# A change to a kernel

A Trainium2 kernel in Tile. Each change is traced through the code before it is run; then its result is given, and at the end why.

## The inputs

From the reference program:

~~~python
D_MODEL = 2048
BATCH = 1
SEQ = 512
DEPTH = 1
PLE_DIM = 256
HEAD_DIM = 128
ATTN_HEADS = 8
RET_HEADS = 8
ATTN_WIDTH = ATTN_HEADS * HEAD_DIM
RET_WIDTH = RET_HEADS * HEAD_DIM
MIX_WIDTH = ATTN_WIDTH + RET_WIDTH
IN_COLS = 3 * ATTN_WIDTH + 4 * RET_WIDTH
D_FF = -(-(8 * D_MODEL) // (3 * 256)) * 256
MOBA_BLOCK = 256
MOBA_TOPK = 3
MOBA_Q_CHUNK = 32
RET_CHUNK = 128
ROPE_THETA = 10000.0
RMS_EPS = 1e-6
NEG_INF = -1e30
kernel_name = "hymba_moba_retnet_hybrid_layer"
_drawn_inputs = setup_inputs
def setup_inputs(seed: int = 0) -> dict:
    key = jax.random.key(seed)
    ks = jax.random.split(key, 20)
    f32 = jnp.float32
    nrm = lambda k, shape, fan: jax.random.normal(k, shape, f32) * (fan ** -0.5)
    gain = lambda k, shape: 1.0 + 0.05 * jax.random.normal(k, shape, f32)
    return {
        "x": jax.random.normal(ks[0], (BATCH, SEQ, D_MODEL), f32),
        "p": jax.random.normal(ks[1], (DEPTH, BATCH, SEQ, PLE_DIM), f32),
        "g_mix": gain(ks[2], (DEPTH, D_MODEL)),
        "w_in": nrm(ks[3], (DEPTH, D_MODEL, IN_COLS), D_MODEL),
        "q_norm": gain(ks[4], (DEPTH, HEAD_DIM)),
        "k_norm": gain(ks[5], (DEPTH, HEAD_DIM)),
        "g_ret": gain(ks[6], (DEPTH, RET_WIDTH)),
        "w_o": nrm(ks[7], (DEPTH, MIX_WIDTH, D_MODEL), MIX_WIDTH),
        "g_ffn": gain(ks[8], (DEPTH, D_MODEL)),
        "w_gate": nrm(ks[9], (DEPTH, D_MODEL, D_FF), D_MODEL),
        "w_up": nrm(ks[10], (DEPTH, D_MODEL, D_FF), D_MODEL),
        "w_down": nrm(ks[11], (DEPTH, D_FF, D_MODEL), D_FF),
        "g_ple": gain(ks[12], (DEPTH, D_MODEL)),
        "w_ple_gate": nrm(ks[13], (DEPTH, D_MODEL, D_MODEL), D_MODEL),
        "b_ple_gate": 0.01 * jax.random.normal(ks[14], (DEPTH, D_MODEL), f32),
        "w_ple_proj": nrm(ks[15], (DEPTH, PLE_DIM, D_MODEL), PLE_DIM),
    }
def setup_inputs(seed=0):
    import zlib
    import numpy as np
    out = dict(_drawn_inputs(seed))
    spreads = {}
    factors = {'q_norm': 8.0, 'k_norm': 8.0, 'g_ret': 2.746, 'g_ple': 23.881, 'b_ple_gate': 200.0}
    for name, (base, spread) in spreads.items():
        noise = np.random.default_rng([zlib.crc32(name.encode()), seed]).standard_normal(out[name].shape)
        drawn = base * np.exp(spread * noise) if base else spread * noise
        out[name] = __import__('jax').numpy.asarray(drawn.astype(out[name].dtype))
    for name, factor in factors.items():
        out[name] = (out[name] * factor).astype(out[name].dtype)
    return out
~~~

## The kernel

This version passes the check below. Parts that the changes do not touch are left out, as marked.

~~~python
import math
from contextlib import ExitStack
import numpy as np
import concourse.bass as bass
import concourse.tile as tile
from concourse import mybir
from concourse._compat import with_exitstack
F32 = mybir.dt.float32
F32R = mybir.dt.float32r
BF16 = mybir.dt.bfloat16
AF = mybir.ActivationFunctionType
ALU = mybir.AluOpType
AX = mybir.AxisListType
P = 128
T = 512
D = 2048
NB = T // P
NC = D // P
NS = D // 512
HD = 128
NPAIR = 4
DFF = 5632
FS = DFF // 512
EPS = 1e-6
NEG = -1e30
SCALE = 1.0 / math.sqrt(HD)
@with_exitstack
def layer_kernel(ctx, tc, x, xT, pT, g_mix, wqk, w_vg, qk_norm, g_ret, w_ow, g_ffn,
# ... lines 29 to 31 left out
    PSUM = bass.MemoryType.PSUM
    def pool(name, bufs=1, side="left", **kw):
        return tc.tile_pool(name=name, bufs=bufs, side=side, reuse_waits="tile", **kw)
    consts = ctx.enter_context(tc.tile_pool(name="consts", bufs=1))
    stat = ctx.enter_context(tc.tile_pool(name="stat", bufs=4))
    rawq = ctx.enter_context(tc.tile_pool(name="rawq", bufs=4))
    wq = ctx.enter_context(tc.tile_pool(name="wq", bufs=3))
    tp_p = ctx.enter_context(tc.tile_pool(name="tp_p", bufs=2, space=PSUM))
    dram = ctx.enter_context(tc.tile_pool(name="dram", bufs=1, space=bass.MemoryType.DRAM))
    def split(H, L, src, scale=None):
        if scale is None:
            nc.scalar.activation(H, src, AF.Copy)
            nc.vector.tensor_tensor(L, src, H.bitcast(F32), op=ALU.subtract)
        else:
            nc.scalar.activation(H, src, AF.Copy, scale=scale)
            nc.vector.scalar_tensor_tensor(L, src, scale, H.bitcast(F32),
                                           op0=ALU.mult, op1=ALU.subtract)
    in_order = [False]
    def matmul(*args, **kw):
        ins = nc.tensor.matmul(*args, **kw)
        if in_order[0]:
            tc.keep_in_program_order(ins)
    def transpose(o, a):
        ins = nc.tensor.transpose(o, a, ident)
        if in_order[0]:
            tc.keep_in_program_order(ins)
    def mm3(o, aH, aL, bH, bL, start, stop, goes_on=False):
        matmul(o, aH, bH, start=start, stop=False, skip_group_check=goes_on)
        matmul(o, aH, bL, start=False, stop=False, skip_group_check=goes_on)
        matmul(o, aL, bH, start=False, stop=stop, skip_group_check=goes_on)
    def sub(o, a, b):
        nc.vector.tensor_tensor(o, a, b, op=ALU.subtract)
    def plus(o, a, b):
        nc.vector.tensor_tensor(o, a, b, op=ALU.add)
    def power(dst, src, n):
        nc.gpsimd.tensor_tensor(dst, src, neghalf[:, :1].to_broadcast([P, n]), op=ALU.pow)
    def rstd_of(ssq, r):
        nc.vector.tensor_reduce(r, ssq, axis=AX.X, op=ALU.add)
        nc.vector.tensor_scalar(r, r, 1.0 / D, EPS, op0=ALU.mult, op1=ALU.add)
        power(r, r, NB)
    def over_partitions(r):
        tp = tp_p.tile([P, T], F32, name="tp", tag="tp")
        for b in range(NB):
            transpose(tp[:, b * P:(b + 1) * P], r[:, b:b + 1].to_broadcast([P, P]))
        return tp
    ident = consts.tile([P, P], F32)
    neghalf = consts.tile([P, 1], F32)
    gm = consts.tile([P, NC], F32)
    gf = consts.tile([P, NC], F32)
    gp = consts.tile([P, NC], F32)
    gr = consts.tile([P, 8], F32)
    nc.vector.memset(neghalf, -0.5)
    nc.scalar.dma_start(gm, g_mix)
    ssq = [stat.tile([P, NB, NS], F32, name=f"ssq{i}", bufs=1) for i in range(3)]
    rstd = [stat.tile([P, NB], F32, name=f"rstd{i}", bufs=1) for i in range(3)]
    ORDER = ["1", "5", "6", "3", "7", "2", "4"]
    def kept(name, n):
        return {p: dram.tile([P, n + 2 if p == "4" and n == 4 else n, 2, 256], F32R, name=f"{name}_{p}")
                for p in ORDER}
    KG = [8, 8, 6]
# ... lines 92 to 95 left out
    xd = [[dram.tile([P, NS, T], F32, name=f"x{i}_{b}") for b in range(NB)] for i in range(4)]
    ppd = [dram.tile([P, NS, T], F32, name=f"pp_{b}") for b in range(NB)]
    vd = [dram.tile([P, NB, 2, 1024], F32R, name=f"v_{i}") for i in range(2)]
    sgd = dram.tile([P, NB, 1024], F32, name="sg")
    BANK = {"1": "X", "5": "Z", "6": "Y", "3": "Z", "7": "Y", "2": "X", "4": "Y"}
    OPENS = "1564"
    SOURCE = {"1": "11", "5": "11", "6": "11", "3": "22", "7": "12", "2": "21", "4": "11"}
    QUARTER = {"3": (0, 1), "7": (1, 1), "2": (0, 0), "4": (1, 0)}
# ... lines 104 to 106 left out
    pools = {}
    def later(n, fn):
        due.setdefault(now[0] + n, []).append(fn)
    def run(before=lambda i: None):
        i = -3
        while i < len(steps) or due:
            now[0] = i
            before(i)
            for n, act in ((2, "extract"), (3, "add"), (0, "multiply")):
                if 0 <= i + n < len(steps):
                    g, p, u = steps[i + n]
                    getattr(g, act)(p, u)
            for fn in due.pop(i, []):
                fn()
            i += 1
        steps.clear()
    def ev_tile(tag, bufs=2, shape=(P, T), name=None, dt=F32):
        return pools["ev"].tile(list(shape), dt, name=name or tag, tag=tag, bufs=bufs)
    def factors(a0, a1, sink):
        lo, hi = slice(0, 256), slice(256, 512)
        t = [ev_tile("t", 2, (P, 2, 256)) for _ in range(2)]
        s1, s2, s3, s4 = t[0][:, 0], t[0][:, 1], t[1][:, 0], t[1][:, 1]
        made = {"1": a0[:, lo], "5": s1, "6": s2, "3": s4, "7": s3, "2": a1[:, lo], "4": a1[:, hi]}
        first = {"5": lambda: sub(s1, a0[:, hi], a1[:, hi]), "6": lambda: sub(s2, a0[:, lo], s1),
                 "3": lambda: sub(s4, a1[:, lo], s2), "7": lambda: sub(s3, a1[:, hi], s2)}
        for p in ORDER:
            if p in first:
                first[p]()
            H, L, end = sink(p)
            split(H, L, made[p])
            end()
    def into(tiles, k):
        return lambda p: (tiles[p][:, k, 0, :], tiles[p][:, k, 1, :], lambda: None)
    def spill(where, k, wait=1):
        def sink(p):
            o = ev_tile("o", 4, (P, 2, 256), dt=F32R)
            store = lambda: nc.sync.dma_start(where[p][:, k].bitcast(F32), o.bitcast(F32))
            return o[:, 0, :], o[:, 1, :], lambda: later(wait, store) if wait else store()
        return sink
    def factor_tile(p):
        return pools.get("s" + p, pools["s"]).tile(
            [P, 8, 2, 256], F32R, name="s" + p, tag="s" + p)
    def reload(tiles, where, n, wait={}):
        def go(p):
            tiles[p] = factor_tile(p)
            nc.sync.dma_start(tiles[p][:, :n].bitcast(F32), where[p][:, :n].bitcast(F32))
            if n == 4 and p == "4":
                nc.sync.dma_start(tiles[p][:, 6:].bitcast(F32), where[p][:, 4:].bitcast(F32))
        return lambda p: later(wait[p], lambda: go(p)) if p in wait else go(p)
    class Group:
        def __init__(self, src, units, tiles, evac, order=None, after=lambda p: None, ready=lambda p, u: None):
            self.src, self.units, self.tiles, self.evac = src, units, tiles, evac
            self.after, self.ready = after, ready
            self.raw, self.bank, self.w, self.next = {}, {}, {}, None
            self.left = {p: len(units) for p in ORDER}
            steps.extend((self, p, u) for p, u in
                         (order or [(p, u) for p in ORDER for u in range(len(units))]))
        def load(self, q, u):
            t = rawq.tile([P, 2, T], F32, name="raw", tag={"11": "l1", "12": "bd"}.get(q, "c"))
            nc.sync.dma_start(t, self.src(int(q[0]) - 1, int(q[1]) - 1, self.units[u]))
            self.raw[q, u] = t
        def load_next(self, q, u):
            if self.next is not None:
                n, m = len(self.units), len(self.next.units)
                for v in [u] + (list(range(n, m)) if u == n - 1 else []):
                    if v < m:
                        self.next.load(q, v)
        def add(self, p, u):
            r = lambda q: self.raw[q, u]
            if p == "5":
                plus(r("11"), r("11"), r("12"))
            elif p == "6":
                plus(r("11"), r("11"), r("22"))
            elif p == "7":
                plus(r("12"), r("12"), r("22"))
                self.load("21", u)
            elif p == "4":
                plus(r("11"), r("11"), r("21"))
                self.load_next("22", u)
        def extract(self, p, u):
            wh = wq.tile([P, 2, T], F32R, name="wh", tag="wh")
            wl = wq.tile([P, 2, T], F32R, name="wl", tag="wl")
            split(wh, wl, self.raw[SOURCE[p], u])
            self.w[p, u] = wh, wl
            if p == "4":
                self.load_next("11", u)
            elif p == "7":
                self.load_next("12", u)
            self.ready(p, u)
        def multiply(self, p, u):
# ... lines 197 to 199 left out
            if first:
                self.bank[k] = [pools.get("chain" + k, pools["chain"]).tile([P, T], F32, name=k + str(b), tag=k + str(b))
# ... lines 202 to 213 left out
    def chained(groups):
        for a, b in zip(groups, groups[1:]):
            a.next = b
        for q in ("11", "12", "22"):
            for u in range(len(groups[0].units)):
                groups[0].load(q, u)
    def evacuate(finish, ahead=None):
        def evac(g, p):
            X, Y, Z = (g.bank.get(k) for k in "XYZ")
            quarter = QUARTER.get(p)
            early = [ahead(*quarter, b) if quarter and ahead else None for b in range(2)]
            def go():
                if p == "1":
                    g.e1 = [ev_tile("e1") for _ in range(2)]
                elif p == "5":
                    g.e5 = [ev_tile("e5") for _ in range(2)]
                elif p == "6":
                    g.v = [ev_tile("v") for _ in range(2)]
                for b in range(2):
                    if p == "1":
                        nc.scalar.activation(g.e1[b], X[b], AF.Copy)
                    elif p == "5":
                        nc.scalar.activation(g.e5[b], Z[b], AF.Copy)
                    elif p == "6":
                        sub(g.v[b], Y[b], g.e1[b])
                    elif p == "3":
                        plus(g.v[b], Z[b], g.v[b])
                        finish(*quarter, b, g.v[b], early[b])
                    elif p == "7":
                        sub(g.e1[b], Y[b], g.e1[b])
                        plus(g.e5[b], g.e5[b], g.e1[b])
                        finish(*quarter, b, g.e5[b], early[b])
                    elif p == "2":
                        finish(*quarter, b, X[b], early[b])
                    elif p == "4":
                        sub(g.e1[b], Y[b], g.e1[b])
                        finish(*quarter, b, g.e1[b], early[b])
            later(1 if p == "5" else 2, go)
        return evac
    def chunk_of(get, k):
        tp = tp_p.tile([P, T], F32, name="tp", tag="tp")
        for b in range(NB):
            transpose(tp[:, b * P:(b + 1) * P], get(b)[:, k * P:(k + 1) * P])
        return tp
    def to_factors(get, k0, sink, gain=None):
        tps = [chunk_of(get, k) for k in (k0, k0 + 1)]
        a1 = ev_tile("A")
        if gain is None:
            nc.scalar.activation(a1, tps[1], AF.Copy)
            factors(tps[0], a1, sink)
        else:
            a0 = ev_tile("A")
            nc.scalar.activation(a0, tps[0], AF.Copy, scale=gain(k0))
            nc.scalar.activation(a1, tps[1], AF.Copy, scale=gain(k0 + 1))
            factors(a0, a1, sink)
    def residual(n, i, units, old, new, turn):
        outs = {}
        def ahead(th, nh, b):
            t = ev_tile("g", 4, name="xin")
            nc.sync.dma_start(t, old(2 * th + b, 2 * n + nh))
            return t
        def finish(th, nh, b, part, t):
            tb = 2 * th + b
            s = 2 * n + nh
            o = t if (th, nh) == (0, 0) else part
            plus(o, part, t)
            later(1, lambda: nc.sync.dma_start(new(tb, s), o))
            if turn is None:
                return
            j, gain, where, tiles = turn
            sq = ev_tile("A", name="sq")
            nc.scalar.activation(sq, o, AF.Square, accum_out=ssq[j][:, tb, s:s + 1])
            outs[tb, nh] = o
            if len([k for k in outs if k[1] == nh]) < NB:
# ... lines 288 to 304 left out
    h = hp.tile([P, NC, 2, T], F32R, name="h", tag="h")
# ... lines 306 to 315 left out
    pools["chain"] = chain_ctx.enter_context(pool("chain", space=PSUM))
    zeros = ev_tile("o", 4, name="zeros", dt=BF16)
    nc.vector.memset(zeros, 0.0)
    warm = ev_tile("v", name="warm")
    nc.scalar.activation(warm[:, :P], zeros[:, :P], AF.Copy)
    idle = tp_p.tile([P, T], F32, name="tp", tag="tp")
    for _ in range(10):
        nc.tensor.matmul(idle, zeros[:, :P], zeros, start=True, stop=True)
    class Plain:
        def __init__(self):
            self.raw, self.w = {}, {}
            steps.extend((self, "q", u) for u in range(NC // 2))
        def load(self, u):
            self.raw[u] = rawq.tile([P, 2, T], F32, name="raw", tag="l1" if u < 4 else "c")
            nc.sync.dma_start(self.raw[u], wqk[0, u])
        def add(self, p, u):
            pass
        def extract(self, p, u):
            self.w[u] = [wq.tile([P, 2, T], F32R, name=n, tag=n) for n in ("wh", "wl")]
            split(*self.w[u], self.raw[u])
        def multiply(self, p, u):
            if u == 0:
                self.acc = [pools["chain"].tile([P, T], F32, name=k, tag=k) for k in ("Y0", "Y1", "Z0", "Z1")]
            wh, wl = self.w.pop(u)
            for b in range(NB):
                at = slice(b * P, (b + 1) * P)
                for c in range(2):
                    k = 2 * u + c
                    mm3(self.acc[b], h[:, k, 0, at], h[:, k, 1, at], wh[:, c, :], wl[:, c, :], k == 0, k == NC - 1)
            if u == NC // 2 - 1:
                later(1, self.evac)
        def evac(self):
            for b in range(NB):
                t = ev_tile("o", 4, name="z0")
                nc.scalar.activation(t, self.acc[b], AF.Copy)
                nc.sync.dma_start(zd[b], t)
    zd = [dram.tile([P, T], F32, name=f"z_{b}") for b in range(NB)]
    first = Plain()
    def h_chunk(k, tag="o", bufs=4):
        t = ev_tile(tag, bufs, name="x")
        nc.sync.dma_start(t, xT[k * P:(k + 1) * P, :])
        nc.scalar.activation(t, t, AF.Copy, scale=gm[:, k:k + 1])
        return t
    def first_factors(k):
        a = [h_chunk(2 * k + c, ("e1", "e5")[c], 2) for c in range(2)]
        lo, hi = slice(0, 256), slice(256, 512)
        t = [ev_tile("v", name="t", shape=(P, 2, 256)) for _ in range(2)]
        s1, s2, s3, s4 = t[0][:, 0], t[0][:, 1], t[1][:, 0], t[1][:, 1]
        sub(s1, a[0][:, hi], a[1][:, hi])
        sub(s2, a[0][:, lo], s1)
        split(s_h["5"][:, k, 0, :], s_h["5"][:, k, 1, :], s1)
        split(s_h["6"][:, k, 0, :], s_h["6"][:, k, 1, :], s2)
        sub(s4, a[1][:, lo], s2)
        sub(s3, a[1][:, hi], s2)
        split(s_h["3"][:, k, 0, :], s_h["3"][:, k, 1, :], s4)
        split(s_h["7"][:, k, 0, :], s_h["7"][:, k, 1, :], s3)
    def values(i):
        def finish(th, nh, b, part, _):
            tb = 2 * th + b
            H = ev_tile("o", 4, name="vH", dt=F32R)
            L = ev_tile("o", 4, name="vL", dt=F32R)
            split(H, L, part, rstd[0][:, tb:tb + 1])
            for k, t in enumerate((H, L)):
                later(1, lambda k=k, t=t: nc.sync.dma_start(
                    vd[i][:, tb, k, nh * T:(nh + 1) * T].bitcast(F32), t.bitcast(F32)))
        return evacuate(finish)
    def gates():
        def finish(th, nh, b, part, _):
            tb = 2 * th + b
            s = ev_tile("o", 4, name="sg") if (th, nh) == (0, 0) else part
            nc.scalar.activation(s, part, AF.Silu, scale=rstd[0][:, tb:tb + 1])
            later(1, lambda: nc.sync.dma_start(sgd[:, tb, nh * T:(nh + 1) * T], s))
        return evacuate(finish)
# ... lines 389 to 392 left out
    nc.sync.dma_start(gf, g_ffn)
    nc.sync.dma_start(gp, g_ple)
    nc.sync.dma_start(gr, g_ret)
    def beside(i):
        if -2 <= i < NC // 2 - 2:
            for k in (2 * i + 4, 2 * i + 5):
                t = h_chunk(k)
                split(h[:, k, 0, :], h[:, k, 1, :], t)
            first.load(i + 2)
        if 4 <= i < 4 + NC // 2:
            first_factors(i - 4)
        for at, q in ((3, "11"), (6, "12"), (8, "22")):
            if at <= i < at + 4:
                groups[0].load(q, i - at)
        if 7 <= i < 23:
            b, s = divmod(i - 7, NS)
            t = ev_tile("o", 4, name="xn")
            nc.sync.dma_start(t, x[b * P:(b + 1) * P, s * T:(s + 1) * T])
            sq = ev_tile("o", 4, name="sq")
            nc.scalar.activation(sq, t, AF.Square, accum_out=ssq[0][:, b, s:s + 1])
        elif i == 23:
            rstd_of(ssq[0], rstd[0])
    run(beside)
    s_ctx.close()
    ev_ctx.close()
    chain_ctx.close()
    mix_ctx = ctx.enter_context(ExitStack())
    ap = mix_ctx.enter_context(pool("ap", side="right"))
    pools["ev"] = ev2 = mix_ctx.enter_context(pool("ev_mix", side="right"))
    acc_ctx = ctx.enter_context(ExitStack())
# ... lines 423 to 427 left out
    pieces = {}
    def at_slot(n, fn):
        pieces.setdefault(slot[0] + n, []).append(fn)
    def tick():
        slot[0] += 1
        for fn in pieces.pop(slot[0], []):
            fn()
    def rp_tile(name, shape=(P, T)):
        return ev2.tile(list(shape), F32, name=name, tag="rp", bufs=4)
    def rm_tile(name, shape=(P, T), dt=F32):
        return ev2.tile(list(shape), dt, name=name, tag="rm", bufs=4)
    hT = [(h[:, k, 0, :], h[:, k, 1, :]) for k in range(NC)]
    tags = ["l1", "bd", "c"]
    stream = [wqk[i, u] for i in range(1, 2 * NPAIR) for u in range(NC // 2)] + [pT] + [w_pp[n] for n in range(NS)]
    ready = []
    def weights():
        while stream and len(ready) < (3 if len(stream) > NS - 1 else 2):
            tags.append(tags.pop(0))
            raw = rawq.tile([P, 2, T], F32, name="raw", tag=tags[0])
            wh = wq.tile([P, 2, T], F32R, name="wh", tag="wh")
            wl = wq.tile([P, 2, T], F32R, name="wl", tag="wl")
            nc.sync.dma_start(raw, stream.pop(0))
            split(wh, wl, raw)
            ready.append((wh, wl))
        return ready.pop(0)
    def projection(rows):
        accs = [acc_p.tile([P, T], F32, name="acc", tag="acc") for _ in range(4)]
        for u in range(NC // 2):
            wh, wl = weights()
            for f in range(4):
                tick()
                at = slice(f * P, (f + 1) * P)
                for c in range(2):
                    k = 2 * u + c
                    H, L = hT[k]
                    if rows:
                        mm3(accs[f], H[:, at], L[:, at], wh[:, c, :], wl[:, c, :], k == 0, k == NC - 1)
                    else:
                        mm3(accs[f], wh[:, c, at], wl[:, c, at], H, L, k == 0, k == NC - 1)
        return accs
    sides = ap.tile([P, 3, P], F32, name="sides", tag="dec")
    mask, gain = sides[:, 0, :], sides[:, 1:, :]
    nc.sync.dma_start(mask, mask_c)
    nc.sync.dma_start(gain, bass.AP(tensor=qk_norm.tensor, offset=qk_norm.offset,
                                    ap=[[0, P], [HD, 2], [1, HD]]))
    nc.vector.tensor_scalar(gain[:, 0, :], gain[:, 0, :], SCALE, None, op0=ALU.mult)
    tab = []
    tabs = [ap.tile([P, 2, NB, HD], F32, name="rope", tag=tag) for tag in ("rope", "rope2")]
    cs, sn = rm_tile("cs", (P, NB, HD)), rm_tile("sn", (P, NB, HD))
    nc.sync.dma_start(cs, rope_c[:, 0])
    nc.sync.dma_start(sn, rope_c[:, 1])
    for s in range(2):
        nc.vector.tensor_tensor(tabs[0][:, s], cs, gain[:, s:s + 1, :].to_broadcast([P, NB, HD]), op=ALU.mult)
        for u in range(2):
            here, there = slice(u * 64, u * 64 + 64), slice(64 - u * 64, 128 - u * 64)
            nc.vector.tensor_tensor(tabs[1][:, s, :, here], sn[:, :, here],
                                    gain[:, s:s + 1, there].to_broadcast([P, NB, 64]), op=ALU.mult)
    rstd1 = rstd[0]
    rstd1sq = stat.tile([P, NB], F32, name="rstd1sq", bufs=1)
    nc.vector.tensor_tensor(rstd1sq, rstd1, rstd1, op=ALU.mult)
    def load_ropeT():
        t = ap.tile([P, 2, T], F32, name="ropeT", tag="rope")
        nc.sync.dma_start(t, ropeT_c)
        bc = rp_tile("bc")
        nc.scalar.activation(bc, over_partitions(rstd1), AF.Copy)
        nc.vector.tensor_tensor(t, t, bc[:, None, :].to_broadcast([P, 2, T]), op=ALU.mult)
        tab.append(t)
    def qk_pair():
        H = ap.tile([P, T], F32R, name="qkH", tag="qkH", bufs=4)
        L = ap.tile([P, T], F32R, name="qkL", tag="qkL", bufs=4)
        return H, L
    def v_of(i):
        v = ap.tile([P, NB, 2, 256], F32R, name="v", tag="v")
        j = i % NPAIR
        for b in range(NB):
            nc.sync.dma_start(v[:, b].bitcast(F32), vd[i // NPAIR][:, b, :, j * 256:(j + 1) * 256].bitcast(F32))
        return v
    def p_tiles():
        PH = ap.tile([P, 1664], F32R, name="PH", tag="PH")
        PL = ap.tile([P, 1664], F32R, name="PL", tag="PL")
        return PH, PL
    def weighted(v, ps, j):
        PH, PL = ps
        hd = slice(j * HD, (j + 1) * HD)
        o = at_p.tile([P, T], F32, name="at", tag="at")
        for kb in range(NB):
            q0 = min(kb, 2) * P
            at = slice(384 * kb + q0, 384 * kb + T)
            mm3(o[:, q0:], v[:, kb, 0, hd], v[:, kb, 1, hd], PH[:, at], PL[:, at], kb == 0, kb == NB - 1)
        return o
    def qk_attn(i):
        made, norms = [], []
        def evac(b, acc):
            z = rp_tile("z", (P, 2, 2, HD))
            m = rm_tile("m", (P, 2, 2, 2, HD // 2))
            a4 = acc.rearrange("p (s h d) -> p s h d", s=2, h=2)
            a5 = acc.rearrange("p (s h u e) -> p s h u e", s=2, h=2, u=2)
            cs, sn = tabs
            nc.vector.tensor_tensor(z, a4, cs[:, :, b, None, :].to_broadcast([P, 2, 2, HD]), op=ALU.mult)
            half = HD // 2
            for u in range(2):
                nc.vector.tensor_tensor(m[:, :, :, u], a5[:, :, :, 1 - u],
                                        sn[:, :, b, None, u * half:(u + 1) * half].to_broadcast([P, 2, 2, half]),
                                        op=ALU.mult)
            ms = stat.tile([P, 4], F32, name="ms")
            sq = rm_tile("sq")
            for j in range(4):
                nc.scalar.activation(sq[:, j * HD:(j + 1) * HD], acc[:, j * HD:(j + 1) * HD],
                                     AF.Square, accum_out=ms[:, j:j + 1])
            nc.vector.tensor_scalar(ms, ms, rstd1sq[:, b:b + 1], 1.0 / HD, op0=ALU.mult, op1=ALU.mult)
            nc.vector.tensor_scalar(ms, ms, EPS, None, op0=ALU.add)
            rs = stat.tile([P, 4], F32, name="rs", tag="rsqk", bufs=2 * NB)
            power(rs, ms, 4)
            nc.vector.tensor_scalar(rs, rs, rstd1[:, b:b + 1], None, op0=ALU.mult)
            plus(z, z, m.rearrange("p s h u e -> p s h (u e)"))
            z3 = z.rearrange("p s h d -> p (s h) d")
            for j in (2, 3):
                nc.scalar.activation(z3[:, j], z3[:, j], AF.Copy, scale=rs[:, j:j + 1])
            made.append(z)
            norms.append(rs)
        if i == 0:
            for b in range(NB):
                t = rm_tile("z0")
                nc.sync.dma_start(t, zd[b])
                evac(b, t)
        else:
            for b, acc in enumerate(projection(True)):
                evac(b, acc)
        return made, norms
    def attend(z, norms, v, j):
        got, pts, ps = [], {}, []
        def turned(s):
            tp = tp_p.tile([P, T], F32, name="tp", tag="tp")
            for b in range(NB):
                transpose(tp[:, b * P:(b + 1) * P], z[b][:, s, j, :])
            H, L = qk_pair()
            split(H, L, tp)
            got.extend([H, L])
        def scores(qb):
            qH, qL, kH, kL = got
            nk = (qb + 1) * P
            q = slice(qb * P, nk)
            n = max(nk, 256)
            s = at_p.tile([P, T], F32, name="at", tag="at")
            mm3(s[:, :n], qH[:, q], qL[:, q], kH[:, :n], kL[:, :n], True, True)
            nc.vector.tensor_tensor(s[:, q], s[:, q], mask, op=ALU.add)
            mx = stat.tile([P, 1], F32, name="mx")
            nc.vector.tensor_reduce(mx, s[:, :nk], axis=AX.X, op=ALU.max, negate=True)
            scale = norms[qb][:, j:j + 1]
            nc.vector.tensor_scalar(mx, mx, scale, None, op0=ALU.mult)
            pt = ap.tile([P, T], F32, name="pt", tag="pt", bufs=2)
            sm = stat.tile([P, 1], F32, name="sm")
            nc.scalar.activation(pt[:, :nk], s[:, :nk], AF.Exp, bias=mx, scale=scale, accum_out=sm)
            nc.vector.reciprocal(sm, sm)
            nc.vector.tensor_scalar(pt[:, :nk], pt[:, :nk], sm, None, op0=ALU.mult)
            pts[qb] = pt
        def weights_turned(qb):
            if not ps:
                ps.extend(p_tiles())
                for t in ps:
                    nc.vector.tensor_scalar(t[:, 1408:1536], ident, 0.0, None, op0=ALU.mult)
            PH, PL = ps
            nk = (qb + 1) * P
            tp = tp_p.tile([P, T], F32, name="tp", tag="tp")
            for kb in range(qb + 1):
                transpose(tp[:, kb * P:(kb + 1) * P], pts[qb][:, kb * P:(kb + 1) * P])
            blocks = lambda t: t.rearrange("p (k c) -> p k c", c=P)[:, qb:4 * qb + 1:3, :]
            split(blocks(PH), blocks(PL), tp[:, :nk].rearrange("p (k c) -> p k c", c=P))
        def result():
            o = weighted(v[0], ps, j)
            a = ev_tile("A", name="o")
            nc.scalar.activation(a, o, AF.Copy)
            return a
        return turned, scores, weights_turned, result
    def qk_ret(i):
        made = []
        def evac(f, acc):
            if f == 2:
                both = ap.tile([P, 2, T], F32, name="zr", tag="rope2")
                z, m = both[:, 0], both[:, 1]
            else:
                z, m = rm_tile("zr"), rm_tile("mr")
            nc.scalar.activation(z, acc, AF.Copy)
            half = HD // 2
            nc.scalar.dma_start(m[:half], z[half:])
            nc.scalar.dma_start(m[half:], z[:half])
            cs, sn = tab[0][:, 0, :], tab[0][:, 1, :]
            nc.vector.tensor_tensor(z, z, cs, op=ALU.mult)
            nc.vector.tensor_tensor(m, m, sn, op=ALU.mult)
            nc.vector.tensor_tensor(z, z, m, op=ALU.add)
            H, L = qk_pair()
            split(H, L, z)
            made.append((H, L))
        for f, acc in enumerate(projection(False)):
            evac(f, acc)
        return made
    def retain(qk, v, j, h):
        (qH, qL), (kH, kL) = qk[j], qk[2 + j]
        own = {}
        def load():
            own["dec"] = ap.tile([P, P + T], F32, name="dec", tag="dec")
            nc.sync.dma_start(own["dec"], decay_c[h])
            own["sg"] = rp_tile("sg", (P, NB, HD))
            nc.sync.dma_start(own["sg"], sgd[:, :, h * HD:(h + 1) * HD])
        def scores(kb):
            if kb == 0:
                own["p"] = p_tiles()
            PH, PL = own["p"]
            q0 = min(kb, 2) * P
            n = T - q0
            d0 = P - (kb * P - q0)
            s = at_p.tile([P, T], F32, name="at", tag="at")
            k = slice(kb * P, (kb + 1) * P)
            mm3(s[:, :n], kH[:, k], kL[:, k], qH[:, q0:], qL[:, q0:], True, True)
            pf = ap.tile([P, T], F32, name="pt", tag="pt", bufs=2)
            nc.vector.tensor_tensor(pf[:, :n], s[:, :n], own["dec"][:, d0:d0 + n], op=ALU.mult)
            at = slice(384 * kb + q0, 384 * kb + T)
            split(PH[:, at], PL[:, at], pf[:, :n])
        def normed(half):
            PH, PL = own["p"]
            if half == 0:
                own["r"] = rp_tile("r", (P, NB, HD))
                own["ms"] = stat.tile([P, NB], F32, name="ms")
                own["sq"] = ap.tile([P, T], F32, name="pt", tag="pt", bufs=2)
            r, ms, sq = own["r"], own["ms"], own["sq"]
            hd = slice(j * HD, (j + 1) * HD)
            o = at_p.tile([P, 2, 2, HD], F32, name="at", tag="at")
            for qb in (2 * half, 2 * half + 1):
                for kb in range(qb + 1):
                    at = slice(384 * kb + qb * P, 384 * kb + (qb + 1) * P)
                    matmul(o[:, qb % 2], PH[:, at], v[0][:, kb, :, hd], start=kb == 0, stop=False)
                    matmul(o[:, qb % 2], PL[:, at], v[0][:, kb, :, hd], start=False, stop=kb == qb)
            both = slice(2 * half, 2 * half + 2)
            nc.scalar.activation(r[:, both], o[:, :, 0], AF.Copy)
            plus(r[:, both], r[:, both], o[:, :, 1])
            for qb in (2 * half, 2 * half + 1):
                nc.scalar.activation(sq[:, qb * P:(qb + 1) * P], r[:, qb], AF.Square, accum_out=ms[:, qb:qb + 1])
            if half == 0:
                return
            nc.vector.tensor_scalar(ms, ms, 1.0 / HD, EPS, op0=ALU.mult, op1=ALU.add)
            rs = stat.tile([P, NB], F32, name="rs")
            power(rs, ms, NB)
            for qb in range(NB):
                nc.vector.scalar_tensor_tensor(r[:, qb], r[:, qb], rs[:, qb:qb + 1], own["sg"][:, qb],
                                               op0=ALU.mult, op1=ALU.mult)
        def result():
            tp = tp_p.tile([P, T], F32, name="tp", tag="tp")
            for qb in range(NB):
                transpose(tp[:, qb * P:(qb + 1) * P], own["r"][:, qb])
            a = ev_tile("A", name="r")
            nc.scalar.activation(a, tp, AF.Copy, scale=gr[:, h:h + 1])
            return a
        return load, scores, normed, result
    def back(p, pairs):
        return nc.sync.dma_start(s_o[p][:, pairs].bitcast(F32), s_mix[p][:, pairs].bitcast(F32))
    def paced(ins, by):
        tc.add_manual_dep(ins.ins, by.ins.name, mybir.DependencyInfo(mybir.DependencyClass.Sync, mybir.DependencyReason.DATA),
                          reason="paced")
    s_o = {}
    def mixed(i, made):
        spilled = spill(s_mix, i, 0)
        direct = into(s_o, i)
        factors(*made, lambda p: (direct if p in s_o else spilled)(p))
    def heads(i, made):
        out, v, plan = [], [], []
        def put(fn, *at):
            plan.extend((n, lambda k=k: fn(k)) for k, n in enumerate(at))
        at_slot(8, lambda: v.append(v_of(i)))
        if i < NPAIR:
            for j, (turns, steps_s, steps_w, last) in enumerate(((11, (14, 15, 18, 19), (18, 19, 22, 23), 26),
                                                                 (20, (24, 25, 28, 29), (28, 29, 32, 33), 38))):
                turned, scores, weights_turned, result = attend(*made, v, j)
                put(turned, turns, turns + 1)
                put(weights_turned, *steps_w)
                put(scores, *steps_s)
                plan.append((last, lambda result=result: out.append(result())))
            if i == 0:
                plan = [(n + 3, fn) for n, fn in plan]
        else:
            for j, (at, steps_s, steps_n, last) in enumerate(((8, (11, 12, 13, 14), (17, 18), 24),
                                                              (16, (19, 20, 21, 22), (25, 26), 31))):
                load, scores, normed, result = retain(made, v, j, 2 * (i - NPAIR) + j)
                plan.append((at, load))
                put(scores, *steps_s)
                put(normed, *steps_n)
                plan.append((last, lambda result=result: out.append(result())))
        for n, fn in plan:
            at_slot(n, fn)
        at_slot(plan[-1][0], lambda: mixed(i, out))
    for i in range(2 * NPAIR):
        if i == NPAIR:
            load_ropeT()
        qk = qk_attn(i) if i < NPAIR else qk_ret(i)
        heads(i, qk)
    h_ctx.close()
    pools["s"] = ctx.enter_context(pool("s2"))
    s_o.update({p: factor_tile(p) for p in "1563"})
    pTH, pTL = weights()
    for n in range(NS):
        wh, wl = weights()
        accs = [acc_p.tile([P, T], F32, name="acc", tag="acc") for _ in range(NB)]
        for b in range(NB):
            tick()
            at = slice(b * P, (b + 1) * P)
            for c in range(2):
                mm3(accs[b], pTH[:, c, at], pTL[:, c, at], wh[:, c, :], wl[:, c, :], c == 0, c == 1)
            t = (rm_tile if n else rp_tile)("pp")
            copied = nc.scalar.activation(t, accs[b], AF.Copy)
            nc.sync.dma_start(ppd[b][:, n], t)
        for p in "156":
            paced(back(p, slice(2 * n, 2 * n + 2 if n < 3 else 7)), copied)
    paced(back("3", slice(0, 7)), copied)
    acc_ctx.close()
    pools["chain"] = ctx.enter_context(pool("chain2", space=PSUM))
    def take_over(i):
        if 0 <= i < 8:
            tick()
            tick()
        if i == 5:
            at_ctx.close()
            pools["chainY"] = ctx.enter_context(pool("chain3", space=PSUM, side="right"))
        if i == 8:
            assert not pieces
            in_order[0] = False
            mix_ctx.close()
            later_s = ctx.enter_context(pool("s3"))
            pools.update({"s" + p: later_s for p in "724"})
            pools["ev"] = ctx.enter_context(pool("ev3", side="right"))
            s_o.update({p: factor_tile(p) for p in "724"})
            for p in "724":
                nc.sync.dma_start(s_o[p].bitcast(F32), s_mix[p].bitcast(F32))
    s_c, s_e = {}, {}
    s_d = [{}, {}, {}]
    turning = {"1": 4, "5": 1}
    groups = []
    for n in range(2):
        groups.append(Group(lambda kh, nh, u, n=n: w_ow[n, kh, nh, u], range(4), s_o,
                            residual(n, 0, 4, lambda tb, s: x[tb * P:(tb + 1) * P, s * T:(s + 1) * T],
                                     lambda tb, s: xd[0][tb][:, s], (1, gf, s_h2, s_c)),
                            None if n else in_units(((0, 1, 2), (3,))),
                            reload(s_c, s_h2, 4, turning) if n else lambda p: None))
    def swiglu(j):
        kg = min(j // 4, 2)
        act = {}
        def finish(th, nh, b, part, _):
# ... lines 773 to 776 left out
            r = rstd[1][:, tb:tb + 1]
            s = ev_tile("g", 4) if th == 0 else part
            nc.scalar.activation(s, part, AF.Silu, scale=r)
            a = act[tb]
            nc.vector.scalar_tensor_tensor(a, a, r, s, op0=ALU.mult, op1=ALU.mult)
            if tb == 3:
                for u in range(2):
# ... lines 784 to 786 left out
    for j in range(FS):
        groups.append(Group(lambda kh, nh, u, j=j: w_gu[j, kh, nh, u], range(4), s_c, swiglu(j),
                            None if j else in_units(((0, 1), (3,), (2,))),
                            reload(s_d[0], s_a[0], KG[0]) if j == FS - 1 else lambda p: None))
    first = [0, 4, 8, 11]
    for kg in range(3):
        for n in range(2):
            after = lambda p: None
            if n == 1:
                after = reload(s_d[kg + 1], s_a[kg + 1], KG[kg + 1]) if kg < 2 else reload(s_e, s_h3, 4, turning)
            groups.append(Group(lambda kh, nh, u, n=n: w_dn[n, kh, nh, u], range(first[kg], first[kg + 1]), s_d[kg],
                                residual(n, kg, first[kg + 1] - first[kg], lambda tb, s, kg=kg: xd[kg][tb][:, s],
                                         lambda tb, s, kg=kg: xd[kg + 1][tb][:, s],
                                         (2, gp, s_h3, s_e) if kg == 2 else None), None, after))
    bias_t = []
    def load_bias():
        for s in range(NS):
            t = ev_tile("o", 4, name="bias")
            nc.sync.dma_start(t, bass.AP(tensor=b_pg.tensor, offset=b_pg.offset + s * T, ap=[[0, P], [1, T]]))
            bias_t.append(t)
    def gate(n):
        def ahead(th, nh, b):
            tb, s = 2 * th + b, 2 * n + nh
            t = [ev_tile("g", 4, name="xin"), ev_tile("g", 4, name="pp")]
            nc.sync.dma_start(t[0], xd[3][tb][:, s])
            nc.sync.dma_start(t[1], ppd[tb][:, s])
            return t
        def finish(th, nh, b, part, t):
            tb, s = 2 * th + b, 2 * n + nh
            o = ev_tile("A", name="y") if (th, nh) == (0, 0) else part
            nc.vector.scalar_tensor_tensor(o, part, rstd[2][:, tb:tb + 1], bias_t[s], op0=ALU.mult, op1=ALU.add)
            nc.scalar.activation(o, o, AF.Sigmoid)
            nc.vector.tensor_tensor(o, o, t[1], op=ALU.mult)
            plus(o, o, t[0])
            nc.sync.dma_start(out[tb * P:(tb + 1) * P, s * T:(s + 1) * T], o)
        return evacuate(finish, ahead)
    for n in range(2):
        groups.append(Group(lambda kh, nh, u, n=n: w_pl[n, kh, nh, u], range(4), s_e, gate(n),
                            None if n else in_units(((0, 1), (3,), (2,)))))
    chained(groups)
    b_at = steps.index((groups[-2], "3", 0))
    def before(i):
        take_over(i)
        if i == b_at:
            load_bias()
    run(before)
def _constants():
    pos = np.arange(T, dtype=np.float32)
    inv_a = np.power(np.float32(10000.0), -np.arange(0, HD, 2, dtype=np.float32) / np.float32(HD))
    inv_r = np.power(np.float32(10000.0), -np.linspace(0.0, 1.0, HD // 2, dtype=np.float32))
    rope = []
    for inv in (inv_a, inv_r):
        ang = (pos[:, None] * inv.astype(np.float32)[None, :]).astype(np.float64)
        c, s = np.cos(ang), np.sin(ang)
        rope.append(np.stack([np.concatenate([c, c], 1), np.concatenate([-s, s], 1)], 0))
    rel = np.arange(-P, T)[None, :] - np.arange(P)[:, None]
    g = 1.0 - 2.0 ** (-5.0 - np.arange(8))
    decay = np.where(rel[None] >= 0, g[:, None, None] ** np.maximum(rel, 0)[None], 0.0) * HD ** -0.5
    m = np.where(np.arange(P)[None, :] <= np.arange(P)[:, None], 0.0, NEG)
    f = lambda a: np.ascontiguousarray(a, dtype=np.float32)
    return {"ident_c": f(np.eye(P)),
            "rope_c": f(rope[0].reshape(2, NB, P, HD).transpose(2, 0, 1, 3)),
            "ropeT_c": f(rope[1].transpose(2, 0, 1)),
            "decay_c": f(decay), "mask_c": f(m)}
def _units(w):
    K, N = w.shape
    return np.ascontiguousarray(w.reshape(K // 256, 2, P, N // 512, 512).transpose(3, 0, 2, 1, 4))
def _quarters(w):
    K, N = w.shape
    return np.ascontiguousarray(w.reshape(K // 512, 2, 2, P, N // 1024, 2, 512).transpose(4, 2, 5, 0, 3, 1, 6))
def _layout(x, p, g_mix, w_in, q_norm, k_norm, g_ret, w_o, g_ffn, w_gate, w_up,
            w_down, g_ple, w_ple_gate, b_ple_gate, w_ple_proj):
    c = np.ascontiguousarray
    W = w_in[0]
# ... lines 861 to 876 left out
def kernel(**inputs):
# ... lines 878 to 882 left out
    for name, a in arrays.items():
        feeds[f"in_{name}"] = a
        args[name] = nc.dram_tensor(f"in_{name}", a.shape, mybir.dt.from_np(a.dtype), kind="ExternalInput").ap()
    o = nc.dram_tensor("out_0", (T, D), F32, kind="ExternalOutput").ap()
# ... lines 887 to 891 left out
~~~

## The check

Each version is built for the chip and then run in the instruction-level simulator with its race detector on. The run must end, and the outputs must be finite and agree with the reference within bounds. A version can fail by a data race, a semaphore race, a deadlock, NaN or inf, wrong values, a read of memory that it has not written, or a refusal by the build. The simulator fills memory that was never written with NaN and refuses most reads of bytes that still belong to an earlier tile. Tile gives a tile its slot at its first write; tiles of one tag take their slots in the order in which the code first writes them, while other ready work may be reordered; a deadlock over slots is found when the kernel is built.

## Change 1, to the kernel above

~~~diff
--- before.py
+++ after.py
@@ -349,7 +349,13 @@
                 t = ev_tile("o", 4, name="z0")
                 nc.scalar.activation(t, self.acc[b], AF.Copy)
                 nc.sync.dma_start(zd[b], t)
+                squares(ms0[b], ev_tile("v", name="sq"), self.acc[b])
     zd = [dram.tile([P, T], F32, name=f"z_{b}") for b in range(NB)]
+    ms0 = [stat.tile([P, 4], F32, name="ms0", bufs=NB) for _ in range(NB)]
+    def squares(ms, junk, of):
+        for j in range(4):
+            nc.scalar.activation(junk[:, j * HD:(j + 1) * HD], of[:, j * HD:(j + 1) * HD],
+                                 AF.Square, accum_out=ms[:, j:j + 1])
     first = Plain()
     def h_chunk(k, tag="o", bufs=4):
         t = ev_tile(tag, bufs, name="x")
@@ -399,18 +405,18 @@
                 t = h_chunk(k)
                 split(h[:, k, 0, :], h[:, k, 1, :], t)
             first.load(i + 2)
-        if 4 <= i < 4 + NC // 2:
-            first_factors(i - 4)
-        for at, q in ((3, "11"), (6, "12"), (8, "22")):
+        if 5 <= i < 5 + NC // 2:
+            first_factors(i - 5)
+        for at, q in ((3, "11"), (7, "12"), (11, "22")):
             if at <= i < at + 4:
                 groups[0].load(q, i - at)
-        if 7 <= i < 23:
-            b, s = divmod(i - 7, NS)
+        if 9 <= i < 25:
+            b, s = divmod(i - 9, NS)
             t = ev_tile("o", 4, name="xn")
             nc.sync.dma_start(t, x[b * P:(b + 1) * P, s * T:(s + 1) * T])
             sq = ev_tile("o", 4, name="sq")
             nc.scalar.activation(sq, t, AF.Square, accum_out=ssq[0][:, b, s:s + 1])
-        elif i == 23:
+        elif i == 25:
             rstd_of(ssq[0], rstd[0])
     run(beside)
     s_ctx.close()
@@ -473,7 +479,10 @@
     nc.vector.tensor_scalar(gain[:, 0, :], gain[:, 0, :], SCALE, None, op0=ALU.mult)
     tab = []
     tabs = [ap.tile([P, 2, NB, HD], F32, name="rope", tag=tag) for tag in ("rope", "rope2")]
-    cs, sn = rm_tile("cs", (P, NB, HD)), rm_tile("sn", (P, NB, HD))
+    cs, sn = (ap.tile([P, NB, HD], F32, name=n, tag="pt", bufs=2) for n in ("cs", "sn"))
+    z0 = ap.tile([P, NB, 2, 256], F32R, name="z0", tag="v")
+    for b in range(NB):
+        nc.sync.dma_start(z0[:, b].rearrange("p c e -> p (c e)").bitcast(F32), zd[b])
     nc.sync.dma_start(cs, rope_c[:, 0])
     nc.sync.dma_start(sn, rope_c[:, 1])
     for s in range(2):
@@ -485,6 +494,9 @@
     rstd1 = rstd[0]
     rstd1sq = stat.tile([P, NB], F32, name="rstd1sq", bufs=1)
     nc.vector.tensor_tensor(rstd1sq, rstd1, rstd1, op=ALU.mult)
+    eps1 = stat.tile([P, NB], F32, name="eps1", bufs=1)
+    nc.vector.reciprocal(eps1, rstd1sq)
+    nc.vector.tensor_scalar(eps1, eps1, EPS, None, op0=ALU.mult)
     def load_ropeT():
         t = ap.tile([P, 2, T], F32, name="ropeT", tag="rope")
         nc.sync.dma_start(t, ropeT_c)
@@ -517,7 +529,7 @@
         return o
     def qk_attn(i):
         made, norms = [], []
-        def evac(b, acc):
+        def evac(b, acc, ms=None):
             z = rp_tile("z", (P, 2, 2, HD))
             m = rm_tile("m", (P, 2, 2, 2, HD // 2))
             a4 = acc.rearrange("p (s h d) -> p s h d", s=2, h=2)
@@ -529,17 +541,13 @@
                 nc.vector.tensor_tensor(m[:, :, :, u], a5[:, :, :, 1 - u],
                                         sn[:, :, b, None, u * half:(u + 1) * half].to_broadcast([P, 2, 2, half]),
                                         op=ALU.mult)
-            ms = stat.tile([P, 4], F32, name="ms")
-            sq = rm_tile("sq")
-            for j in range(4):
-                nc.scalar.activation(sq[:, j * HD:(j + 1) * HD], acc[:, j * HD:(j + 1) * HD],
-                                     AF.Square, accum_out=ms[:, j:j + 1])
-            nc.vector.tensor_scalar(ms, ms, rstd1sq[:, b:b + 1], 1.0 / HD, op0=ALU.mult, op1=ALU.mult)
-            nc.vector.tensor_scalar(ms, ms, EPS, None, op0=ALU.add)
+            if ms is None:
+                ms = stat.tile([P, 4], F32, name="ms")
+                squares(ms, rm_tile("sq"), acc)
+            plus(z, z, m.rearrange("p s h u e -> p s h (u e)"))
+            nc.vector.tensor_scalar(ms, ms, 1.0 / HD, eps1[:, b:b + 1], op0=ALU.mult, op1=ALU.add)
             rs = stat.tile([P, 4], F32, name="rs", tag="rsqk", bufs=2 * NB)
             power(rs, ms, 4)
-            nc.vector.tensor_scalar(rs, rs, rstd1[:, b:b + 1], None, op0=ALU.mult)
-            plus(z, z, m.rearrange("p s h u e -> p s h (u e)"))
             z3 = z.rearrange("p s h d -> p (s h) d")
             for j in (2, 3):
                 nc.scalar.activation(z3[:, j], z3[:, j], AF.Copy, scale=rs[:, j:j + 1])
@@ -547,9 +555,7 @@
             norms.append(rs)
         if i == 0:
             for b in range(NB):
-                t = rm_tile("z0")
-                nc.sync.dma_start(t, zd[b])
-                evac(b, t)
+                evac(b, z0[:, b].rearrange("p c e -> p (c e)").bitcast(F32), ms0[b])
         else:
             for b, acc in enumerate(projection(True)):
                 evac(b, acc)
@@ -606,7 +612,7 @@
                 both = ap.tile([P, 2, T], F32, name="zr", tag="rope2")
                 z, m = both[:, 0], both[:, 1]
             else:
-                z, m = rm_tile("zr"), rm_tile("mr")
+                z, m = [(rp_tile if f == 3 else rm_tile)(n) for n in ("zr", "mr")]
             nc.scalar.activation(z, acc, AF.Copy)
             half = HD // 2
             nc.scalar.dma_start(m[:half], z[half:])
@@ -692,10 +698,10 @@
         out, v, plan = [], [], []
         def put(fn, *at):
             plan.extend((n, lambda k=k: fn(k)) for k, n in enumerate(at))
-        at_slot(8, lambda: v.append(v_of(i)))
+        at_slot(17 if i <= NPAIR else 8, lambda: v.append(v_of(i)))
         if i < NPAIR:
-            for j, (turns, steps_s, steps_w, last) in enumerate(((11, (14, 15, 18, 19), (18, 19, 22, 23), 26),
-                                                                 (20, (24, 25, 28, 29), (28, 29, 32, 33), 38))):
+            for j, (turns, steps_s, steps_w, last) in enumerate(((12, (15, 16, 19, 20), (19, 20, 23, 24), 27),
+                                                                 (21, (25, 26, 39, 40), (29, 30, 42, 43), 46))):
                 turned, scores, weights_turned, result = attend(*made, v, j)
                 put(turned, turns, turns + 1)
                 put(weights_turned, *steps_w)
@@ -705,15 +711,17 @@
                 plan = [(n + 3, fn) for n, fn in plan]
         else:
             for j, (at, steps_s, steps_n, last) in enumerate(((8, (11, 12, 13, 14), (17, 18), 24),
-                                                              (16, (19, 20, 21, 22), (25, 26), 31))):
+                                                              (18, (19, 20, 21, 22), (25, 26), 31))):
                 load, scores, normed, result = retain(made, v, j, 2 * (i - NPAIR) + j)
-                plan.append((at, load))
                 put(scores, *steps_s)
                 put(normed, *steps_n)
+                plan.append((at, load))
                 plan.append((last, lambda result=result: out.append(result())))
+            if i == NPAIR:
+                plan = [(n + 6, fn) for n, fn in plan]
         for n, fn in plan:
             at_slot(n, fn)
-        at_slot(plan[-1][0], lambda: mixed(i, out))
+        at_slot(plan[-1][0] + (2 if i < NPAIR else 9 if i < 2 * NPAIR - 1 else 0), lambda: mixed(i, out))
     for i in range(2 * NPAIR):
         if i == NPAIR:
             load_ropeT()
@@ -731,9 +739,12 @@
             at = slice(b * P, (b + 1) * P)
             for c in range(2):
                 mm3(accs[b], pTH[:, c, at], pTL[:, c, at], wh[:, c, :], wl[:, c, :], c == 0, c == 1)
-            t = (rm_tile if n else rp_tile)("pp")
+            if n:
+                t = rm_tile("pp")
+            else:
+                t = rp_tile("pp") if b > 1 else ap.tile([P, T], F32, name="pp", tag="pt", bufs=2)
             copied = nc.scalar.activation(t, accs[b], AF.Copy)
-            nc.sync.dma_start(ppd[b][:, n], t)
+            nc.gpsimd.dma_start(ppd[b][:, n], t)
         for p in "156":
             paced(back(p, slice(2 * n, 2 * n + 2 if n < 3 else 7)), copied)
     paced(back("3", slice(0, 7)), copied)
~~~

### Trace

1. Diff in order.
- `Plain.evac`: adds `squares(ms0[b], ev_tile("v", name="sq"), self.acc[b])`; PSUM acc read, tag "v" scratch, stat tiles `ms0` (tag ms0, 4 bufs).
- `beside`: `first_factors` from 5, "12" loads at 7, "22" at 11, x squares 9..24, rstd at 25.
- `cs, sn` move from tag rm to tag pt; `z0` takes tag v in `ap`, filled from `zd`.
- `eps1` added; the q/k norm is computed without `rstd1`.
- `evac` takes an optional `ms`; i = 0 reads `z0`.
- `qk_ret`: f == 3 uses rp tiles.
- `heads`: v at 17 for i <= 4, new attention slots, j = 1 load at 18, i = 4 shifted by 6, `mixed` delayed by 2, 9 or 0.
- pp: b 0 and 1 of n = 0 use tag pt; stores issue from gpsimd.

2. Who writes `ms0` and `squares` before use? Both names are bound before `run(beside)`, and `evac` runs inside it. The accumulator writes columns 0..3 of each of four tiles. ScalarE may read PSUM, and `junk` is a full [128, 512] fp32 tile. The i = 0 `evac` modifies `ms0[b]` only after that. Nothing is left unwritten here.

3. Do the new `beside` slots lose an iteration? `first_factors` covers 5..12 (k 0..7), "11" 3..6, "12" 7..10, "22" 11..14, four units each. Squares: i = 9 gives (0,0), 16 gives (1,3), 24 gives (3,3); `elif i == 25` follows. `Plain` adds 8 steps and the groups follow it; their exact count depends on partly omitted lines, while `run` goes on to `len(steps)`. The old last trip was 23. Three value and gate groups would give far more than 25 trips.

4. Norm arithmetic: old rs = rstd·(S·rstd²/128 + EPS)^-0.5. New rs = (S/128 + EPS/rstd²)^-0.5. Dividing inside the root by rstd² gives the same value. For i = 0, `zd` holds raw accumulators too. `eps1[:, b:b + 1]` is a [P, 1] scalar in SBUF, legal on VectorE.

5. `z0`: [P, 4, 2, 256] has 512 elements per b, and `rearrange("p c e -> p (c e)")` gives [P, 512], matching `zd[b]`. F32R is bitcast on both the DMA write and the read. Tag v is next written by `v_of(0)` at slot 17, after `qk_attn(0)` has traced its readers. `cs`/`sn` in tag pt are consumed by `tabs` before the first scores at slot 18. Both close.

6. Slots: each projection ticks 8·4 = 32 times, so position n above 32 of head i is n − 32 of head i + 1.
- i = 1: pt allocated at 15, 16, 19, 20, 25, 26, 39, 40 and read at 19, 20, 23, 24, 29, 30, 42, 43. At 19 the plan holds `weights_turned` ahead of `scores`, so the read is traced first. The next head's first pt is at 47.
- PH: first at 19 and 29; results at 27 and 46; the next at 51.
- i = 0, shifted 3: last result at 49, i.e. 17 of head 1. That piece was appended before `v_of(1)` at 17, so it reads v first.
- i = 3: result at 46 = 14, v of head 4 at 17, PH at 17.

7. Could qkH deadlock at i = 4? Four slots: head 3's j = 0 pair is done at 20, but its j = 1 pair is read by scores at 39 and 40, traced after `qk_ret(4)` asks for four. The f = 2 and f = 3 splits must wait. What must run first are positions 33..40. The projection for i = 5 needs acc slots, freed by `nc.scalar.activation(z, acc, AF.Copy)`. Its z for f = 0, 1 takes the four rm tiles, f = 2 takes rope2, f = 3 takes two rp tiles, and head 3's z tiles are last read by `turned` at 22. So all accs drain without the waiting splits, ready work may be reordered, and no PE instruction up to position 40 reads the new H. Head 4's scores start at 17. No cycle appears.

8. rp for i = 4: sg 14, r 23, sg 24, r 31, then zr and mr, whose slots come from sg (last read 24) and r (last read 30). The remaining r is read at 37 = 5, before head 5's r at 17. For j = 1 of later heads, load at 18 precedes scores at 19 and follows `normed(1)` at 18; dec was last read at 14. This closes.

9. Delayed `mixed` and tag A (2 bufs): head 5 makes A at 24 and 31, mixes at 40 = 8, and the next A is at 24. Head 4: 30, 37, mixed 46 = 14. Head 3: 27, 46, mixed 48 = 16, next A at 30. Lifetimes are sound.

10. Where do the factors go after the delay? The sink is chosen when it runs: `(direct if p in s_o else spilled)(p)`. Head 6 has i = 6 < 7, so mixed is at 31 + 9 = 40. Projection 7 supplies ticks 1..32. Then `heads(7)`, `h_ctx.close()` and `s_o.update({p: factor_tile(p) for p in "1563"})` run. The pp loop ticks 33..36 at n = 0 and 37..40 at n = 1. So head 6 mixes at n = 1, b = 3, when "1", "5", "6" and "3" are already in `s_o`. Its factors for them are written directly to `s_o[p][:, 6]` and not to `s_mix[p][:, 6]`. Before the change, position 31 lay inside projection 7, `s_o` was empty, and all seven were spilled.

11. Does anything still read `s_mix` pair 6 for those? `back(p, slice(2 * n, 2 * n + 2 if n < 3 else 7))` at n = 3 copies pair 6 for "156", and `back("3", slice(0, 7))` copies pairs 0..6. Neither line is changed. The printed writers of `s_mix` are the spills in `mixed`: heads 0..5 write pairs 0..5 (head 5 mixes at 40 = tick 8 of projection 7, still with empty `s_o`). Pair 6 of "1", "5", "6", "3" in DRAM has no writer. The DMA reads unwritten bytes, and since it is traced after the direct writes it also replaces good factors in `s_o`. Ordering by Tile cannot supply the missing write.

12. Remaining places: head 7 adds 0, so mixed is at 31; 16 pp ticks plus 16 in `take_over` reach 32, so `assert not pieces` holds. Head 6's "7", "2", "4" are spilled and read back at i == 8. The pp tiles in tag pt precede head 7's first scores at 11. A gpsimd store from SBUF to DRAM is legal, and Tile supplies its semaphore.

13. Weighing: the slot reuse and norm changes close. The unwritten `s_mix[p][:, 6]` is met on every schedule, at the `back` copies of n = 3. The expected first failure is that read of never-written DRAM; the NaN it carries into the w_o multiply is the consequence, and could be the symptom reported instead.

Verdict before the run: it reads memory that it has not written, or goes out of bounds (chance of passing: 4 in 100).

### Result

The version produced NaN or inf.

~~~text
NonfiniteError: mix_1_86 has 65536 nan elements, 100%
~~~

## Trying a fix

Steps 10 and 11 already find it. The name mix_1_86 is likely the `s_mix` tile of factor "1"; its 65536 NaN elements are 128 x 2 x 256, the single pair 6 that `back` copies at n = 3. All of it, 100%, was never written.

~~~diff
--- before.py
+++ after.py
@@ -722,5 +722,5 @@
         for n, fn in plan:
             at_slot(n, fn)
-        at_slot(plan[-1][0] + (2 if i < NPAIR else 9 if i < 2 * NPAIR - 1 else 0), lambda: mixed(i, out))
+        at_slot(plan[-1][0] + (2 if i < NPAIR else 9 if i < 2 * NPAIR - 2 else 0), lambda: mixed(i, out))
     for i in range(2 * NPAIR):
         if i == NPAIR:
~~~

Head 6 now mixes at 31, inside projection 7, while `s_o` is empty, so all seven factors are spilled before any `back`. Head 5 mixes at tick 8 of that projection, ahead of head 6's `A` tiles at 24 and 31, and head 7 is unchanged. No slot is added. The remaining risk is a second fault hidden behind the NaN, in the reused slots or the pp stores; the traced lifetimes make that unlikely. Chance of passing: 87 in 100.

The patched version passed the check.

The run confirms, in the simulator and not on a chip, that head 6's factors again reach `s_mix` before `back` fetches them. The patch cures the fault. It gives up head 6's delay of 9, so its `mixed` returns to 31, while heads 4 and 5 keep theirs. Copies that leave out pair 6 would be another place to mend, which would keep the delay; no run shown tested that.

## Why change 1 failed

The rule is that every byte that a copy reads from a DRAM tile needs a writer, and that a sink chosen as the code is traced has to be chosen on the same side as the later copies assume. It comes from the check's NaN fill and from the code. Before the change, position 31 of head 6 lay inside projection 7, while `s_o` was still empty, and that protected the unchanged `back` calls. A chip would be harmed too: the copies are traced after the direct writes and put stale DRAM bytes over good factors.

The trace in hindsight. The cause was forecast correctly; the first symptom was named as an unwritten read, while the check reported NaN in that DRAM tile. Steps 10 and 11 decided it. Step 13 left the symptom open, and the message settles it: the NaN is named on the mix tile, not on a result of the w_o multiply. The line that makes `s_mix` is left out, so that `mix_1_86` is its tile of factor "1" rests on the name and the element count, which fit the copy of pair 6. Step 3's remark on three groups rested on partly omitted lines. Step 7 rested on ready work being reordered; the build reached a run, so no slot deadlock was found. The patched version moves only head 6's `mixed` and keeps the slot and norm changes; its pass settles their remaining doubts for the simulator only.

To carry over. When a change delays a piece whose sink is chosen while the code is traced, such as `direct if p in s_o else spilled`, count its ticks against the line that fills `s_o`, then check that every later copy from the other buffer still has a writer for each pair.
